# Finer-grained handoffs in the front part: split early modulation weight loads, per-slice release of the normalised activations to the projection, and router logits computed directly in token layout

A Trainium2 kernel in raw Bass, reviewed for correctness before it was run.

## The reference

~~~python
import jax, jax.numpy as jnp
from jax import lax
import numpy as np
D_MODEL = 1024
BATCH = 1
SEQ = 256
DEPTH = 1
HEAD_DIM = 64
N_Q_HEADS = 8
N_KV_HEADS = 2
Q_PER_KV = N_Q_HEADS // N_KV_HEADS
ATTN_WIDTH = N_Q_HEADS * HEAD_DIM
KV_WIDTH = N_KV_HEADS * HEAD_DIM
WINDOW = 128
ATT_BLOCK = 128
CHUNK = 128
N_SG_GROUPS = 8
SG_GROUP_DIM = 64
SG_WIDTH = N_SG_GROUPS * SG_GROUP_DIM
SPLIT_SIZES = (ATTN_WIDTH, KV_WIDTH, KV_WIDTH, SG_WIDTH, SG_WIDTH, D_MODEL, D_MODEL)
IN_WIDTH = sum(SPLIT_SIZES)
SPLIT_POINTS = tuple(int(v) for v in np.cumsum(SPLIT_SIZES)[:-1])
N_EXPERTS = 32
TOP_K = 4
D_EXPERT = D_MODEL
SWIGLU_LIMIT = 7.0
SWIGLU_ALPHA = 1.702
MOE_BLOCK = 256
NORM_EPS = 1e-6
kernel_name = 'hybrid_gmlp_swa_sink_moe_block'
def rmsnorm(x, g):
    xf = x.astype(jnp.float32)
    xf = xf * lax.rsqrt(jnp.mean(xf * xf, axis=-1, keepdims=True) + NORM_EPS)
    return (xf * g.astype(jnp.float32)).astype(x.dtype)
def layernorm(x, g, b):
    xf = x.astype(jnp.float32)
    mu = jnp.mean(xf, axis=-1, keepdims=True)
    var = jnp.mean(jnp.square(xf - mu), axis=-1, keepdims=True)
    y = (xf - mu) * lax.rsqrt(var + NORM_EPS) * g.astype(jnp.float32) + b.astype(jnp.float32)
    return y.astype(x.dtype)
def alibi_slopes(n_heads):
    return jnp.asarray(2.0 ** (-8.0 * np.arange(1, n_heads + 1) / n_heads), dtype=jnp.float32)
def sliding_window_attention(q, k, v, sinks):
    B, S, _ = q.shape
    nb = S // ATT_BLOCK
    q = q.reshape(B, nb, ATT_BLOCK, N_KV_HEADS, Q_PER_KV, HEAD_DIM)
    k = k.reshape(B, nb, ATT_BLOCK, N_KV_HEADS, HEAD_DIM)
    v = v.reshape(B, nb, ATT_BLOCK, N_KV_HEADS, HEAD_DIM)
    def with_prev(t):
        prev = jnp.pad(t[:, :-1], ((0, 0), (1, 0), (0, 0), (0, 0), (0, 0)))
        return jnp.concatenate([prev, t], axis=2)
    kb, vb = with_prev(k), with_prev(v)
    scores = jnp.einsum('bnqhgd,bnkhd->bnhgqk', q, kb,
                        preferred_element_type=jnp.float32) * (HEAD_DIM ** -0.5)
    qi = jnp.arange(ATT_BLOCK)[:, None]
    kj = jnp.arange(2 * ATT_BLOCK)[None, :]
    dist = qi + ATT_BLOCK - kj
    in_win = (dist >= 0) & (dist < WINDOW)
    blk = jnp.arange(nb)[:, None, None]
    mask = in_win[None] & ((blk > 0) | (kj[None] >= ATT_BLOCK))
    slopes = alibi_slopes(N_Q_HEADS).reshape(N_KV_HEADS, Q_PER_KV)
    logits = scores - slopes[:, :, None, None] * dist.astype(jnp.float32)
    logits = jnp.where(mask[None, :, None, None], logits, -jnp.inf)
    sink = sinks.astype(jnp.float32).reshape(N_KV_HEADS, Q_PER_KV)[None, None, :, :, None, None]
    m = jnp.maximum(jnp.max(logits, axis=-1, keepdims=True), sink)
    p = jnp.exp(logits - m)
    probs = p / (jnp.sum(p, axis=-1, keepdims=True) + jnp.exp(sink - m))
    out = jnp.einsum('bnhgqk,bnkhd->bnqhgd', probs.astype(v.dtype), vb)
    return out.reshape(B, S, ATTN_WIDTH)
def chunked_spatial_gating(u, v, ln_g, ln_b, w_s, b_s):
    B, S, _ = u.shape
    nc = S // CHUNK
    vn = layernorm(v, ln_g, ln_b).reshape(B, nc, CHUNK, N_SG_GROUPS, SG_GROUP_DIM)
    causal = jnp.tril(jnp.ones((CHUNK, CHUNK), dtype=bool))
    w = jnp.where(causal[None], w_s, 0.0).astype(vn.dtype)
    mixed = jnp.einsum('gts,bcsgd->bctgd', w, vn) + b_s.T.astype(vn.dtype)[None, None, :, :, None]
    return u * mixed.reshape(B, S, SG_WIDTH)
def moe_ffn(h, w_router, b_router, w1, b1, w2, b2):
    B, S, D = h.shape
    T = B * S
    xt = h.reshape(T, D)
    logits = (xt @ w_router).astype(jnp.float32) + b_router.astype(jnp.float32)
    top_vals, top_idx = lax.top_k(logits, TOP_K)
    gates = jax.nn.softmax(top_vals, axis=-1)
    A = T * TOP_K
    flat_e = top_idx.reshape(A)
    flat_tok = jnp.arange(A, dtype=jnp.int32) // TOP_K
    flat_w = gates.reshape(A)
    order = jnp.argsort(flat_e, stable=True)
    se, stok, sw = flat_e[order], flat_tok[order], flat_w[order]
    counts = jnp.bincount(flat_e, length=N_EXPERTS)
    padded = (counts + MOE_BLOCK - 1) // MOE_BLOCK * MOE_BLOCK
    starts = jnp.cumsum(counts) - counts
    pends = jnp.cumsum(padded)
    pstarts = pends - padded
    slot = pstarts[se] + (jnp.arange(A, dtype=jnp.int32) - starts[se])
    n_blocks = -(-A // MOE_BLOCK) + N_EXPERTS
    P = n_blocks * MOE_BLOCK
    slot_tok = jnp.full((P,), T, dtype=jnp.int32).at[slot].set(stok)
    slot_w = jnp.zeros((P,), dtype=jnp.float32).at[slot].set(sw)
    block_start = jnp.arange(n_blocks, dtype=pends.dtype) * MOE_BLOCK
    block_e = jnp.minimum(jnp.searchsorted(pends, block_start, side='right'), N_EXPERTS - 1)
    x_pad = jnp.concatenate([xt, jnp.zeros((1, D), xt.dtype)], axis=0)
    xs = x_pad[slot_tok].reshape(n_blocks, MOE_BLOCK, D)
    def expert_block(args):
        xb, e = args
        hb = xb @ w1[e] + b1[e]
        g, lin = hb[:, :D_EXPERT], hb[:, D_EXPERT:]
        g = jnp.minimum(g, SWIGLU_LIMIT)
        lin = jnp.clip(lin, -SWIGLU_LIMIT, SWIGLU_LIMIT)
        act = g * jax.nn.sigmoid(SWIGLU_ALPHA * g) * (lin + 1.0)
        return act @ w2[e] + b2[e]
    ys = lax.map(expert_block, (xs, block_e)).reshape(P, D)
    ys = ys * slot_w[:, None].astype(ys.dtype)
    out = jax.ops.segment_sum(ys, slot_tok, num_segments=T + 1)[:T]
    return out.reshape(B, S, D)
def setup_inputs(seed: int = 0) -> dict:
    key = jax.random.key(seed)
    ks = jax.random.split(key, 28)
    L, D, E, I = DEPTH, D_MODEL, N_EXPERTS, D_EXPERT
    nrm = lambda k, shape, s: jax.random.normal(k, shape, jnp.float32) * s
    gain = lambda k, shape: 1.0 + 0.05 * jax.random.normal(k, shape, jnp.float32)
    return {
        'x': nrm(ks[0], (BATCH, SEQ, D), 1.0),
        'c': nrm(ks[1], (BATCH, D), 1.0),
        'w_mod': nrm(ks[2], (L, D, 6 * D), D ** -0.5),
        'b_mod': nrm(ks[3], (L, 6 * D), 0.02),
        'g_pre_mix': gain(ks[4], (L, D)),
        'g_post_mix': gain(ks[5], (L, D)),
        'w_in': nrm(ks[6], (L, D, IN_WIDTH), D ** -0.5),
        'b_in': nrm(ks[7], (L, IN_WIDTH), 0.02),
        'attn_sinks': nrm(ks[8], (L, N_Q_HEADS), 0.5),
        'sg_ln_g': gain(ks[9], (L, SG_WIDTH)),
        'sg_ln_b': nrm(ks[10], (L, SG_WIDTH), 0.02),
        'sg_w': nrm(ks[11], (L, N_SG_GROUPS, CHUNK, CHUNK), CHUNK ** -0.5),
        'sg_b': gain(ks[12], (L, N_SG_GROUPS, CHUNK)),
        'w_br_attn': nrm(ks[13], (L, ATTN_WIDTH, D), ATTN_WIDTH ** -0.5),
        'w_br_sg': nrm(ks[14], (L, SG_WIDTH, D), SG_WIDTH ** -0.5),
        'w_out': nrm(ks[15], (L, D, D), D ** -0.5),
        'b_out': nrm(ks[16], (L, D), 0.02),
        'g_pre_ffn': gain(ks[17], (L, D)),
        'g_post_ffn': gain(ks[18], (L, D)),
        'w_router': nrm(ks[19], (L, D, E), D ** -0.5),
        'b_router': nrm(ks[20], (L, E), 0.01),
        'w_mlp1': nrm(ks[21], (L, E, D, 2 * I), D ** -0.5),
        'b_mlp1': nrm(ks[22], (L, E, 2 * I), 0.02),
        'w_mlp2': nrm(ks[23], (L, E, I, D), I ** -0.5),
        'b_mlp2': nrm(ks[24], (L, E, D), 0.02),
    }
def reference(x, c, w_mod, b_mod, g_pre_mix, g_post_mix, w_in, b_in, attn_sinks,
              sg_ln_g, sg_ln_b, sg_w, sg_b, w_br_attn, w_br_sg, w_out, b_out,
              g_pre_ffn, g_post_ffn, w_router, b_router, w_mlp1, b_mlp1, w_mlp2, b_mlp2):
    c_act = jax.nn.silu(c)
    for l in range(DEPTH):
        mod = (c_act @ w_mod[l] + b_mod[l])[:, None, :]
        shift1, scale1, gate1, shift2, scale2, gate2 = jnp.split(mod, 6, axis=-1)
        h = rmsnorm(x, g_pre_mix[l]) * (1.0 + scale1) + shift1
        z = h @ w_in[l] + b_in[l]
        q, k, v, u_sg, v_sg, g_att, g_sg = jnp.split(z, SPLIT_POINTS, axis=-1)
        y_att = sliding_window_attention(q, k, v, attn_sinks[l])
        y_sg = chunked_spatial_gating(jax.nn.gelu(u_sg), jax.nn.gelu(v_sg),
                                      sg_ln_g[l], sg_ln_b[l], sg_w[l], sg_b[l])
        merged = (jax.nn.sigmoid(g_att) * (y_att @ w_br_attn[l])
                  + jax.nn.sigmoid(g_sg) * (y_sg @ w_br_sg[l]))
        y = merged @ w_out[l] + b_out[l]
        x = x + gate1 * rmsnorm(y, g_post_mix[l])
        h = rmsnorm(x, g_pre_ffn[l]) * (1.0 + scale2) + shift2
        y = moe_ffn(h, w_router[l], b_router[l], w_mlp1[l], b_mlp1[l], w_mlp2[l], b_mlp2[l])
        x = x + gate2 * rmsnorm(y, g_post_ffn[l])
    return x
_drawn_inputs = setup_inputs
def setup_inputs(seed=0):
    import zlib
    import numpy as np
    out = dict(_drawn_inputs(seed))
    spreads = {}
    factors = {'b_mlp1': 5.979, 'b_mlp2': 8.0}
    for name, (base, spread) in spreads.items():
        noise = np.random.default_rng([zlib.crc32(name.encode()), seed]).standard_normal(out[name].shape)
        drawn = base * np.exp(spread * noise) if base else spread * noise
        out[name] = __import__('jax').numpy.asarray(drawn.astype(out[name].dtype))
    for name, factor in factors.items():
        out[name] = (out[name] * factor).astype(out[name].dtype)
    return out
~~~

## The kernel before

This version passed the check below.

Parts that the change does not touch are left out, as marked.

~~~python
from contextlib import ExitStack
import numpy as np
import concourse.bass as bass
import concourse.mybir as mybir
F32 = mybir.dt.float32
I32 = mybir.dt.int32
ACT = mybir.ActivationFunctionType
ALU = mybir.AluOpType
AX = mybir.AxisListType
P = 128
SEQ, D = 256, 1024
TT = SEQ // P
KT = D // P
HEADS, KV_HEADS, HD = 8, 2, 64
GROUPS, SGW = 8, 512
EXPERTS, TOP_K = 32, 4
BLK = 32
MAX_BLOCKS = SEQ // BLK
HALF = 512
NQ, QW = 4, D // 4
QUARTER = 32
ALPHA, LIMIT, EPS = 1.702, 7.0, 1e-6
SLOTS, PIECE = 6, KT * D
FRONT_SLOTS = 3
FAR = 1.0e30
MASKED = -1.0e30
UNROUTED = 10000.0
MOD_EARLY, IN_PIECES, MOD_LATE = [0, 1], [2, 4, 6, 8], [3, 5, 7, 9]
BR_PIECE, OUT_PIECE, FRONT_PIECES = 10, 11, 12
V_C, V_GPREMIX, V_BQ, V_BK, V_BU, V_BG, V_ROWS = 0, 8, 16, 20, 21, 25, 41
RANKS = EXPERTS - 2
FULLER = RANKS // 2 - 1
FULL_RANKS = [(5 * k + 12) % FULLER for k in range(FULLER)]
EMPTY_RANKS = list(range(RANKS - 1, FULLER - 1, -1))
RANK_OF_TURN = ([EMPTY_RANKS[0]] + [r for pair in zip(FULL_RANKS, EMPTY_RANKS[1:]) for r in pair]
                + [EMPTY_RANKS[-1]])
def layer_program(nc, t, out):
    ctx = ExitStack()
    with ctx:
        def sb(name, shape, dt=F32):
            return ctx.enter_context(nc.sbuf_tensor(name, shape, dt))
        def sem(name):
            return ctx.enter_context(nc.semaphore(name))
        W = sb("weight_slots", [P, SLOTS, KT, D])
        h2 = sb("h2", [P, TT, D])
        ident = sb("ident", [P, P])
        slot_iota = sb("slot_iota", [P, SEQ])
        b1q = sb("b1q", [P, HALF])
        posx = sb("posx", [P, TT, EXPERTS])
        gates = sb("gates", [P, TT, EXPERTS])
        order = sb("order", [P, EXPERTS], I32)
        nblk = sb("nblk", [P, EXPERTS], I32)
        sel = sb("sel", [P, TT, BLK])
        gsel = sb("gsel", [P, TT, NQ, BLK])
        bsel = sb("bsel", [P, 4, BLK])
        work_sb = sb("work_sb", [P, 7, QW])
        xg_rows, xgT, gbuf, sig, lbuf, actT, y_sb = (work_sb[:, i, :] for i in range(7))
        gm = sb("gm", [P, TT, P])
        mod_late = sb("mod_late", [P, 2, HALF])
        post_rows = sb("post_rows", [P, 2, HALF])
        small = sb("small", [P, 456])
        work_flat = work_sb[:].rearrange("p a b -> p (a b)")
        U, ones = work_flat[:, 0:P], work_flat[:, P:2 * P]
        gT = mod_late[0:EXPERTS, 0, 0:SEQ].rearrange("p (t q) -> p t q", t=TT)
        lgT = work_flat[0:EXPERTS, 256:512]
        b2_sb = work_flat[0:EXPERTS, 512:1536]
        wr = work_flat[:, 1536:1792].rearrange("p (k e) -> p k e", k=KT)
        front = W[:, FRONT_SLOTS:SLOTS, :, :].rearrange("p s k n -> p (s k n)")
        place = [0]
        def fb(*dims):
            n = int(np.prod(dims))
            a = front[:, place[0]:place[0] + n]
            place[0] += n
            assert place[0] <= FRONT_SLOTS * PIECE, place[0]
            names = [f"d{i}" for i in range(len(dims))]
            return a if len(dims) == 1 else a.rearrange(
                f"p ({' '.join(names)}) -> p {' '.join(names)}",
                **{n: d for n, d in zip(names, dims)})
        gate_sig = fb(16, SEQ)
        yattT, ysgT = fb(4, SEQ), fb(4, SEQ)
# ... lines 81 to 84 left out
        x_sb = fb(TT, D)
        hT = fb(KT, SEQ)
        xn = fb(TT, D)
        at = place[0] - 2 * TT * D
# ... lines 89 to 130 left out
        def scols(*dims):
# ... lines 132 to 134 left out
            a = small[:, sm[0] - n:sm[0]]
            return a if len(dims) == 1 else a.rearrange("p (a b) -> p a b", a=dims[0])
        bias_router = scols(EXPERTS)
        revidx = scols(EXPERTS)
# ... lines 139 to 146 left out
        banks = ctx.enter_context(nc.psum_tensor("banks", [P, 8, 512], F32))
        big = banks[:, 4:8, :]
        bigf = big.rearrange("p b n -> p (b n)")
        mod_ps = banks[:, 3, :]
        bank_g, bank_l, bank_y, bank_x = (banks[:, b, 0:QW] for b in range(4))
        turned_g = bank_g
        y_ps = bigf.rearrange("p (t n) -> p t n", t=TT)
        h2T_ps = bigf.rearrange("p (t k q) -> p t k q", t=TT, k=KT)
        sums = big.rearrange("p q (t n) -> p q t n", t=TT)
        park = nc.dram_tensor("parked", (P, (TT + 1) * D), F32).ap()
        slot_full = [sem(f"slot_full_{s}") for s in range(SLOTS)]
        br_sg_full = sem("br_sg_full")
        w2_rest_full = [sem("w2_rest_full_even"), sem("w2_rest_full_odd")]
        distance_ready = sem("distance_ready")
        early_issued, rest_may_go = sem("early_issued"), sem("rest_may_go")
        in_rest_full = sem("in_rest_full")
        x_in, vecs_in, bmod_in, sgw_in, cols_in = map(sem, (
            "x_in", "vecs_in", "bmod_in", "sgw_in", "cols_in"))
        warm_ready = sem("warm_ready")
        consts_ready, masked_w = sem("consts_ready"), sem("masked_w")
        dve_step, act_step, pool_step = sem("dve_step"), sem("act_step"), sem("pool_step")
        sq_ready, xn_ready, xnT_full = sem("sq_ready"), sem("xn_ready"), sem("xnT_full")
        cact_ready, csig_ready = sem("cact_ready"), sem("csig_ready")
        k_swapped = sem("k_swapped")
        root_in, root_out = sem("root_in"), sem("root_out")
        mod_full, mod_ready = sem("mod_full"), sem("mod_ready")
        mod_evac, modT_full, late_in, lgT_full, lgT_ready = map(sem, (
            "mod_evac", "modT_full", "late_in", "lgT_full", "lgT_ready"))
        hT_dve, hT_act = sem("hT_dve"), sem("hT_act")
        z_full, z_evac = sem("z_full"), sem("z_evac")
        scores_full, logits_ready, probs_exp, probs_ready = map(sem, (
            "scores_full", "logits_ready", "probs_exp", "probs_ready"))
        negm_ready, sink_exp = sem("negm_ready"), sem("sink_exp")
        pT_full, pT_evac = sem("pT_full"), sem("pT_evac")
        att_full, att_evac = sem("att_full"), sem("att_evac")
        vsg_biased, vsg_gelu, vsg_ready, v_ready = map(sem, (
            "vsg_biased", "vsg_gelu", "vsg_ready", "v_ready"))
        mix_full, ysg_ready = sem("mix_full"), sem("ysg_ready")
        mod_rows_ready, rowb_full, rowb_evac = map(sem, (
            "mod_rows_ready", "rowb_full", "rowb_evac"))
        br_full, merged_ready = sem("br_full"), sem("merged_ready")
        y_full, y_biased, ysq_ready = sem("y_full"), sem("y_biased"), sem("ysq_ready")
        x1_ready, x1sq_ready, h2_ready = sem("x1_ready"), sem("x1sq_ready"), sem("h2_ready")
        h2T_full, h2T_evac, h2T_dve = sem("h2T_full"), sem("h2T_evac"), sem("h2T_dve")
        logits_full, lg_ready = sem("logits_full"), sem("lg_ready")
        negtop_ready, gexp_ready, chosen_ready = map(sem, (
            "negtop_ready", "gexp_ready", "chosen_ready"))
        pos_full, gates_ready, gT_full, gT_ready = map(sem, (
            "pos_full", "gates_ready", "gT_full", "gT_ready"))
        order_ready, sums_open = sem("order_ready"), sem("sums_open")
        table_ready, front_done, parked = sem("table_ready"), sem("front_done"), sem("parked")
        sel_ready, gsel_ready, bsel_ready, pool_waits, g_ready, l_ready, gl_ready, act_ready = map(
            sem, ("sel_ready", "gsel_ready", "bsel_ready", "pool_waits", "g_ready", "l_ready",
                  "gl_ready", "act_ready"))
        xg_evac, xgT_ready, gm_ready, sig_ready, actT_ready, res_ready = map(sem, (
            "xg_evac", "xgT_ready", "gm_ready", "sig_ready", "actT_ready", "res_ready"))
        gather_full, xturn_full, gm_full, g_full, l_full, aturn_full, res_full, combined = map(
# ... lines 204 to 207 left out
        def piece(w):
            return w.rearrange("(k p) n -> p k n", p=P)
        w_mod, w_in = piece(t["w_mod"][0]), piece(t["w_in"][0])
        w_br_attn, w_br_sg = piece(t["w_br_attn"][0]), piece(t["w_br_sg"][0])
        w_out = piece(t["w_out"][0])
# ... lines 213 to 216 left out
        IN_W = t["w_in"].shape[2]
        x1_back = W[:, 0, 0:TT, :]
        row_back = W[:, 0, TT, :]
        y_out = W[:, 1, 0:TT, :]
        fsq_scratch = W[:, 1, TT:2 * TT, :]
        piece_done = [(mod_full, 1), (mod_full, 2), (z_full, 11), (mod_full, 3), (z_full, 17),
                      (mod_full, 4), (z_full, 25), (mod_full, 5), (z_full, 31), (mod_full, 6),
                      (br_full, KT), (y_full, 2 * TT)]
        block = ctx.enter_context(nc.Block())
        @block.sync
        def _(sp):
            for n in range(FRONT_PIECES):
                s = n % FRONT_SLOTS
                if n >= FRONT_SLOTS:
                    sp.wait_ge(*piece_done[n - FRONT_SLOTS])
                if n == 1:
                    sp.wait_ge(early_issued, 1)
                if n in MOD_EARLY:
                    sp.dma_start(W[:, s], w_mod[:, :, n * D:(n + 1) * D]).then_inc(slot_full[s], 16)
                elif n == IN_PIECES[0]:
                    for h in range(2):
                        sp.dma_start(W[:, s, :, h * HALF:(h + 1) * HALF],
                                     w_in[:, :, h * HALF:(h + 1) * HALF]
                                     ).then_inc((slot_full[s], in_rest_full)[h], 16)
                    sp.sem_inc(rest_may_go, 1)
                elif n in IN_PIECES:
                    a = IN_PIECES.index(n) * D
                    b = min(a + D, IN_W)
                    sp.dma_start(W[:, s, :, 0:b - a], w_in[:, :, a:b]).then_inc(slot_full[s], 16)
                elif n in MOD_LATE:
                    a = (MOD_LATE.index(n) + 2) * D
                    sp.dma_start(W[:, s], w_mod[:, :, a:a + D]).then_inc(slot_full[s], 16)
                elif n == BR_PIECE:
                    sp.dma_start(W[:, s, 0:4], w_br_attn).then_inc(slot_full[s], 16)
                    sp.dma_start(W[:, s, 4:8], w_br_sg).then_inc(br_sg_full, 16)
                else:
                    sp.dma_start(W[:, s], w_out).then_inc(slot_full[s], 16)
            def load_w2(e, half):
                for rows_half, done in ((slice(0, 4), slot_full[3 * half + 2]),
                                        (slice(4, 8), w2_rest_full[half])):
                    sp.dma_start(W[:, 3 * half + 2, rows_half], w2[e, :, rows_half]).then_inc(done, 16)
            def load(e, half, value):
                s = 3 * half
                sp.wait_ge(g_full, value)
                sp.dma_start(W[:, s], w1[e, :, :, 0:D]).then_inc(slot_full[s], 16)
                sp.wait_ge(l_full, value)
                sp.dma_start(W[:, s + 1], w1[e, :, :, D:2 * D]).then_inc(slot_full[s + 1], 16)
                sp.wait_ge(res_full, value)
                load_w2(e, half)
            sp.wait_ge(*piece_done[FRONT_PIECES - 3])
            sp.dma_start(W[:, 0], w1[0, :, :, 0:D]).then_inc(slot_full[0], 16)
            sp.wait_ge(*piece_done[FRONT_PIECES - 2])
            sp.dma_start(W[:, 1], w1[0, :, :, D:2 * D]).then_inc(slot_full[1], 16)
            sp.wait_ge(merged_ready, KT)
            sp.dma_start(W[:, 3], w1[1, :, :, 0:D]).then_inc(slot_full[3], 16)
            sp.wait_ge(*piece_done[FRONT_PIECES - 1])
            load_w2(0, 0)
# ... lines 274 to 278 left out
            sp.wait_ge(front_done, 1)
            sp.dma_start(W[:, 4], w1[1, :, :, D:2 * D]).then_inc(slot_full[4], 16)
            load_w2(1, 1)
            sp.wait_ge(order_ready, 1)
# ... lines 283 to 305 left out
        def _(pool):
            g = nc.gpsimd
            g.memset(ident[:], 0.0).then_inc(pool_step, 1)
            g.memset(ones, 1.0).then_inc(pool_step, 1)
            pool.wait_ge(pool_step, 2)
# ... lines 311 to 382 left out
        def _(act):
            s = nc.scalar
            def spread_vector(dst, src, done):
                act.dma_start(dst, src.rearrange("(q n) -> q n", n=QW).unsqueeze(1).to_broadcast(
                    [NQ, QUARTER, QW])).then_inc(done, 16)
            b_in = t["b_in"]
            vec_loads = [
# ... lines 390 to 407 left out
            for half in range(2):
                act.dma_start(sg_bias[half * HD:(half + 1) * HD],
                              t["sg_b"].rearrange("l (j h) t -> (l h) j t", h=2)[half:half + 1]
                              .to_broadcast([HD, 4, P])).then_inc(cols_in, 16)
            act.dma_start(wr, t["w_router"][0].rearrange("(k p) e -> p k e", p=P)).then_inc(cols_in, 16)
            act.dma_start(b2_sb, t["b_mlp2"][0]).then_inc(cols_in, 16)
            act.dma_start(b1q[:], t["b_mlp1"].rearrange("l e (n c) -> (l e n) c", c=HALF)
                          ).then_inc(cols_in, 16)
            for i in range(4):
                spread_vector(mod_late[:, i // 2, (i % 2) * QW:(i % 2 + 1) * QW],
                              b_mod[D * (i + 2):D * (i + 3)], late_in)
            spread_vector(post_rows[:, 0, 0:QW], t["g_post_mix"][0], late_in)
            spread_vector(post_rows[:, 1, 0:QW], t["g_pre_ffn"][0], late_in)
            spread_vector(post_rows[:, 1, QW:2 * QW], t["g_post_ffn"][0], late_in)
            act.wait_ge(warm_ready, 1)
            act.wait_ge(z_full, 1)
            s.copy(vecT[:, 0:V_ROWS], banks[:, 0, 0:V_ROWS]).then_inc(z_evac, 1)
            act.wait_ge(z_evac, 1)
            s.activation(csig, vecT[:, V_C:V_C + KT], ACT.Sigmoid).then_inc(csig_ready, 1)
            for m in range(TT):
                act.wait_ge(x_in, 16 * TT)
                s.activation(xn[:, m, :], x_sb[:, m, :], ACT.Square,
                             accum_out=sumsq[:, m:m + 1]).then_inc(sq_ready, 1)
            def root(n, dst, scale=1.0):
                act.wait_ge(root_in, n + 1)
                s.activation(dst, dst, ACT.Sqrt, scale=float(scale)).then_inc(root_out, 1)
            root(0, rstd)
            act.wait_ge(modT_full, 1)
            for i in range(2):
                last = s.copy(modT[:, KT * i:KT * (i + 1)].rearrange("p (q j) -> p j q", j=2),
                              mod_ps[:, QW * i:QW * (i + 1)].rearrange(
                                  "p (j q n) -> p j q n", j=2, q=NQ)[:, :, :, 0])
            last.then_inc(mod_ready, 1)
            act.wait_ge(xnT_full, 1)
            act.wait_ge(mod_ready, 2)
            for k in range(KT // 2, KT):
                last = s.activation(hT[:, k, :], bigf[:, k * SEQ:(k + 1) * SEQ], ACT.Identity,
                                    bias=modT[:, k:k + 1], scale=A1[:, k:k + 1])
            last.then_inc(hT_act, 1)
            for half in range(2):
                act.wait_ge(z_full, 2 + half)
                s.copy(wT[:, 4 * half:4 * half + 4, :],
                       banks[:, 1 + half, :].rearrange("p (g t) -> p g t", g=4)
                       ).then_inc(z_evac, 1)
            def z_tile(r, dst, width, func, bias):
                act.wait_ge(z_full, r + 1)
                src = banks[:, r % 3, 0:width]
                if bias is None:
                    s.copy(dst, src).then_inc(z_evac, 1)
                else:
                    s.activation(dst, src, func, bias=bias).then_inc(z_evac, 1)
            def gate_tile(j):
                z_tile(15 + j, gate_sig[:, j, :], SEQ, ACT.Sigmoid, vecT[:, V_BG + j:V_BG + j + 1])
            def exps(b, L):
                act.wait_ge(negm_ready, 2 * b + 1)
                for h in range(HEADS):
                    last = s.activation(L[:, h, :], L[:, h, :], ACT.Exp, scale=0.125,
                                        bias=negm[:, b, h:h + 1], accum_out=den[:, b, h:h + 1])
                last.then_inc(probs_exp, 1)
                act.wait_ge(negm_ready, 2 * b + 2)
                s.activation(sinkp[:, b, :], sinkp[:, b, :], ACT.Exp).then_inc(sink_exp, 1)
            for j in range(4):
                z_tile(3 + j, qT[:, j, :], SEQ, ACT.Identity, vecT[:, V_BQ + j:V_BQ + j + 1])
            z_tile(7, kT, SEQ, ACT.Identity, vecT[:, V_BK:V_BK + 1])
            act.wait_ge(z_evac, 8)
            s.copy(kT_swapped[0:HD, :], kT[HD:P, :])
            s.copy(kT_swapped[HD:P, :], kT[0:HD, :]).then_inc(k_swapped, 1)
            z_tile(8, v_tok.rearrange("p t c -> p (t c)"), SEQ, None, None)
            for j in range(4):
# ... lines 477 to 489 left out
            for r in range(3):
                act.wait_ge(pT_full, r + 1)
                b = 2 * (r % 2)
                s.copy(pT[:, 8 * r:8 * r + 8, :].rearrange("p i q -> p (i q)"),
                       bigf[:, b * 512:(b + 2) * 512]).then_inc(pT_evac, 1)
            act.wait_ge(att_full, 1)
            s.copy(yattT.rearrange("p j s -> p (j s)"), bigf[:, 1024:2048]).then_inc(att_evac, 1)
            for i in range(2):
                act.wait_ge(rowb_full, i + 1)
                act.wait_ge(ysg_ready, 1)
                for j, r in enumerate(((0, 2), (1, 3))[i]):
                    s.copy(rows[:, r, :].rearrange("p (q n) -> p q n", q=NQ),
                           big[:, :, j * QW:(j + 1) * QW]).then_inc(rowb_evac, 1)
            def squares(src, m, sums_of, ready, scratch, done):
                for h in range(2):
                    c = slice(h * HALF, (h + 1) * HALF)
                    act.wait_ge(ready, 2 * m + h + 1)
                    s.activation(scratch[:, m, c], src[:, m, c], ACT.Square,
                                 accum_out=sums_of[:, 2 * m + h:2 * m + h + 1]).then_inc(done, 1)
            def h2T_quarter(i):
                act.wait_ge(h2T_full, i + 1)
                m, k = i // 2, slice(4 * (i % 2), 4 * (i % 2) + 4)
                s.copy(hT[:, k, m * P:(m + 1) * P], h2T_ps[:, m, k, :]).then_inc(h2T_evac, 1)
            for m in range(TT):
                squares(xn, m, sumsq_y, y_biased, h2, ysq_ready)
                root(2 + 2 * m, rstd_y[:, m:m + 1], D)
                if m == TT - 1:
                    h2T_quarter(0)
                    h2T_quarter(1)
                squares(x_sb, m, sumsq_x1, x1_ready, xn, x1sq_ready)
                root(3 + 2 * m, rstd_x1[:, m:m + 1], D)
            h2T_quarter(2)
            s.activation(warm, warm, ACT.Exp).then_inc(act_step, 1)
            act.wait_ge(lgT_full, 1)
            s.copy(lgT, banks[0:EXPERTS, 0, 0:SEQ]).then_inc(lgT_ready, 1)
            act.wait_ge(negtop_ready, 1)
            for m in range(TT):
                last = s.activation(gates[:, m, :], padded[:, m, 0:EXPERTS], ACT.Exp, bias=negtop[:, m:m + 1])
            last.then_inc(gexp_ready, 1)
            act.wait_ge(gT_full, 1)
            s.copy(gT.rearrange("p t q -> p (t q)"),
                   banks[0:EXPERTS, 3, 0:SEQ]).then_inc(gT_ready, 1)
            for done in (xg_evac, xgT_ready, sig_ready, actT_ready):
                act.sem_inc(done, 1)
            act.wait_ge(table_ready, 1)
            blk = act.alloc_register("act_block")
            act.reg_mov(blk, 1)
            def gathered(count, read):
                act.wait_ge(gather_full, count)
                act.wait_ge(xturn_full, read)
                s.copy(xg_rows, bank_x).then_inc(xg_evac, 1)
                act.wait_ge(xturn_full, count)
                act.wait_ge(l_full, read)
                s.copy(xgT, bank_y).then_inc(xgT_ready, 1)
            gathered(2, 1)
            def turns(first, end):
                with act.Fori(first, end) as i:
                    n = act.value_load(nblk[0:1, bass.ds(i, 1)], min_val=1, max_val=MAX_BLOCKS)
                    with act.Fori(0, n) as _c:
# ... lines 549 to 551 left out
                        act.wait_ge(act_ready, prev)
                        s.activation(sig, gbuf, ACT.Sigmoid, scale=ALPHA).then_inc(sig_ready, 1)
                        gathered(act.snap(prev + 2), this)
                        act.wait_ge(gm_full, this)
                        act.wait_ge(combined, this)
                        s.copy(gm[:].rearrange("p t q -> p (t q)"), turned_g).then_inc(gm_ready, 1)
                        act.wait_ge(aturn_full, this)
                        act.wait_ge(res_full, prev)
                        s.copy(actT, bank_l).then_inc(actT_ready, 1)
                        act.wait_ge(res_full, this)
                        act.wait_ge(combined, this)
                        s.copy(y_sb, bank_y).then_inc(res_ready, 1)
                        act.reg_add(blk, blk, 1)
            turns(0, 2)
# ... lines 566 to 578 left out
        def _(dve):
# ... lines 580 to 594 left out
            v.tensor_tensor(cact, vecT[:, V_C:V_C + KT], csig, ALU.mult).then_inc(cact_ready, 1)
            dve.wait_ge(sq_ready, TT)
            rstd_of(rstd, sumsq, D)
            for m in range(TT):
                v.tensor_scalar(xn[:, m, :], x_sb[:, m, :], rstd[:, m:m + 1], None,
                                ALU.mult).then_inc(xn_ready, 1)
            dve.wait_ge(mod_full, 2)
            dve.wait_ge(bmod_in, 16 * 2)
            v.tensor_tensor(mod_early, mod_early, mod_ps, ALU.add).then_inc(mod_evac, 1)
            dve.wait_ge(mod_ready, 1)
            v.scalar_tensor_tensor(out=A1, in0=modT[:, 8:16], scalar=1.0,
                                   in1=vecT[:, V_GPREMIX:V_GPREMIX + KT],
                                   op0=ALU.add, op1=ALU.mult).then_inc(mod_ready, 1)
            dve.wait_ge(mod_ready, 2)
            dve.wait_ge(xnT_full, 1)
            for k in range(KT // 2):
                last = v.tensor_scalar(hT[:, k, :], bigf[:, k * SEQ:(k + 1) * SEQ], A1[:, k:k + 1],
                                       modT[:, k:k + 1], ALU.mult, ALU.add)
            last.then_inc(hT_dve, 1)
            dve.wait_ge(cols_in, 16 * 13)
            link(v.tensor_scalar(sink8, sink8, 8.0, None, ALU.mult))
            dve.wait_ge(z_evac, 9)
            v.tensor_tensor(v_tok, v_tok, bias_v.unsqueeze(1).to_broadcast([P, TT, P]),
                            ALU.add).then_inc(v_ready, 1)
            def logits(b, L, src, dist_b):
                dve.wait_ge(scores_full, b + 1)
                for h in range(HEADS):
                    slope = 2.0 ** (-8.0 * (h + 1) / HEADS)
                    last = v.scalar_tensor_tensor(out=L[:, h, :], in0=dist_b, scalar=-8.0 * slope,
                                                  in1=src[:, (h % 2) * 4 + h // 2, :], op0=ALU.mult, op1=ALU.add)
                last.then_inc(logits_ready, 1)
                dve.wait_ge(logits_ready, b + 1)
                link(v.tensor_reduce(mx[:, b, :], L, AX.X, ALU.max))
                link(v.tensor_tensor(mx[:, b, :], mx[:, b, :], sink8, ALU.max))
# ... lines 629 to 648 left out
            logits(1, L0, bigf[:, 0:1024].rearrange("p (h k) -> p h k", h=HEADS), dist[:, P:2 * P])
            dve.wait_ge(late_in, 16 * 7)
            dve.wait_ge(mod_full, 4)
            link(v.tensor_tensor(mod_late[:, 0, :], mod_late[:, 0, :], mod_ps, ALU.add))
# ... lines 653 to 727 left out
            dve.wait_ge(h2T_full, 4)
            v.tensor_copy(hT[:, 4:8, P:2 * P], h2T_ps[:, 1, 4:8, :]).then_inc(h2T_dve, 1)
            dve.wait_ge(logits_full, 1)
            lg = padded[:, :, 0:EXPERTS]
# ... lines 732 to 770 left out
            R = RANKS
# ... lines 772 to 823 left out
                                ALU.add).then_inc(out_ready, 1)
        @block.tensor
        def _(pe):
            mm, tr = nc.tensor.matmul, nc.tensor.transpose
            def piece_in(n):
                pe.wait_ge(slot_full[n % FRONT_SLOTS], 16 * (n // FRONT_SLOTS + 1))
                return W[:, n % FRONT_SLOTS]
            pe.wait_ge(consts_ready, 1)
            pe.wait_ge(vecs_in, 16 * 6)
            tr(banks[:, 0, 0:V_ROWS], vec_rows[0:V_ROWS, :],
               ident[0:V_ROWS, 0:V_ROWS]).then_inc(z_full, 1)
            def modulation(i, n):
                w = piece_in(n)
                at = (i % 2) * QW
                for k in range(KT):
                    for q in range(NQ):
                        last = mm(mod_ps[q * QUARTER:(q + 1) * QUARTER, at:at + QW],
                                  cact[:, k:k + 1].to_broadcast([P, QUARTER]),
                                  w[:, k, q * QW:(q + 1) * QW], start=(k == 0),
                                  stop=(k == KT - 1))
                last.then_inc(mod_full, 1)
            pe.wait_ge(cact_ready, 1)
            modulation(0, MOD_EARLY[0])
            pe.wait_ge(xn_ready, TT)
            for k in range(KT):
                for m in range(TT):
                    last = tr(bigf[:, k * SEQ + m * P:k * SEQ + (m + 1) * P],
                              xn[:, m, k * P:(k + 1) * P], ident[:])
            last.then_inc(xnT_full, 1)
            modulation(1, MOD_EARLY[1])
            pe.wait_ge(mod_evac, 1)
            for j in range(4):
                last = tr(mod_ps[:, j * P:(j + 1) * P], mod_early[:, j * P:(j + 1) * P], ident[:])
            last.then_inc(modT_full, 1)
            pe.wait_ge(sgw_in, 16)
            for half in range(2):
                for g in range(4):
                    last = tr(banks[:, 1 + half, g * P:(g + 1) * P],
                              sg_rows[:, 4 * half + g, :], ident[:])
                last.then_inc(z_full, 1)
            pe.wait_ge(hT_dve, 1)
            pe.wait_ge(hT_act, 1)
            def z_bank(r):
                pe.wait_ge(z_evac, r - 2)
                return banks[:, r % 3, :]
            def z_transposed(r, w, cols):
                b = z_bank(r)
                for k in range(KT):
                    last = mm(b[:, 0:SEQ], w[:, k, cols], hT[:, k, :], start=(k == 0),
                              stop=(k == KT - 1))
                last.then_inc(z_full, 1)
            w = piece_in(IN_PIECES[0])
            for j in range(4):
                z_transposed(3 + j, w, slice(j * P, (j + 1) * P))
            pe.wait_ge(in_rest_full, 16)
            z_transposed(7, w, slice(512, 640))
            b = z_bank(8)
            for m in range(TT):
                for k in range(KT):
                    last = mm(b[:, m * P:(m + 1) * P], hT[:, k, m * P:(m + 1) * P],
                              w[:, k, 640:768], start=(k == 0), stop=(k == KT - 1))
            last.then_inc(z_full, 1)
            for j in range(2):
                z_transposed(9 + j, w, slice(768 + j * P, 768 + (j + 1) * P))
            def scores(b, width):
                pe.wait_ge(z_evac, 8)
                pe.wait_ge(k_swapped, 1)
                q = slice(P, 2 * P) if b == 0 else slice(0, P)
                for h in range(HEADS):
                    part = slice((h % 2) * HD, (h % 2 + 1) * HD)
                    keys = kT if h % 2 == h // 4 else kT_swapped
                    at = ((h % 2) * 4 + h // 2) * width
                    last = mm(bigf[:, at:at + width], qT[part, h // 2, q],
                              keys[part, 0:width], start=True, stop=True)
                last.then_inc(scores_full, 1)
# ... lines 899 to 916 left out
            for j in range(8):
                z_transposed(17 + j, w, slice(j * P, (j + 1) * P))
            pe.wait_ge(mod_evac, 2)
            modulation(4, MOD_LATE[2])
            w = piece_in(IN_PIECES[3])
# ... lines 922 to 968 left out
            for n in range(KT):
# ... lines 970 to 974 left out
                for side, src in ((0, yattT), (1, ysgT)):
                    for k in range(4):
                        last = mm(banks[:, n % 3, side * SEQ:(side + 1) * SEQ],
                                  w[:, 4 * side + k, n * P:(n + 1) * P], src[:, k, :],
                                  start=(k == 0), stop=(k == 3))
                last.then_inc(br_full, 1)
            w = piece_in(OUT_PIECE)
            pe.wait_ge(merged_ready, KT)
            pe.wait_ge(rowb_evac, 4)
            for m in range(TT):
                for h in range(2):
                    c = slice(h * 512, (h + 1) * 512)
                    for k in range(KT):
                        last = mm(y_ps[:, m, c], mT[:, k, m * P:(m + 1) * P], w[:, k, c],
                                  start=(k == 0), stop=(k == KT - 1))
                    last.then_inc(y_full, 1)
            for m in range(TT):
                for h in range(2):
                    pe.wait_ge(h2_ready, 2 * m + h + 1)
                    for k in range(4 * h, 4 * h + 4):
                        last = tr(h2T_ps[:, m, k, :], h2[:, m, k * P:(k + 1) * P], ident[:])
                    last.then_inc(h2T_full, 1)
            pe.wait_ge(h2T_evac, 3)
            pe.wait_ge(h2T_dve, 1)
            for k in range(KT):
                last = mm(banks[0:EXPERTS, 0, 0:SEQ], wr[:, k, :], hT[:, k, :], start=(k == 0),
                          stop=(k == KT - 1))
            last.then_inc(lgT_full, 1)
            pe.wait_ge(lgT_ready, 1)
            for m in range(TT):
                last = tr(banks[:, 1, m * EXPERTS:(m + 1) * EXPERTS], lgT[:, m * P:(m + 1) * P],
                          ident[0:EXPERTS, 0:EXPERTS])
            last.then_inc(logits_full, 1)
            pe.wait_ge(chosen_ready, 1)
            pe.wait_ge(consts_ready, 5)
            E = EXPERTS
            mm(banks[:, 2, 0:E], U, chosen[:, 0, :], start=True, stop=True)
            mm(banks[:, 2, E:2 * E], ones, chosen[:, 0, :], start=True, stop=False)
            mm(banks[:, 2, E:2 * E], U, chosen[:, 1, :], start=False, stop=True)
            mm(banks[:, 2, 2 * E:3 * E], ones, chosen[:, 0, :], start=True, stop=False)
            mm(banks[:, 2, 2 * E:3 * E], ones, chosen[:, 1, :], start=False,
               stop=True).then_inc(pos_full, 1)
            pe.wait_ge(gates_ready, 1)
            for m in range(TT):
                last = tr(banks[0:E, 3, m * P:(m + 1) * P], gates[:, m, :], ident[:])
            last.then_inc(gT_full, 1)
            pe.wait_ge(gT_ready, 1)
            def open_sums(quarters):
                for q in quarters:
                    for m in range(TT):
                        last = mm(sums[:, q, m, :], gT[:, m, :], b2_sb[:, q * QW:(q + 1) * QW],
                                  start=(m == 0), stop=False, skip_group_check=True)
                return last
            open_sums((0, 1))
            for done in (xturn_full, gm_full, g_full, l_full, aturn_full, res_full, combined,
                         gather_full):
                pe.sem_inc(done, 1)
            pe.wait_ge(table_ready, 1)
            blk = pe.alloc_register("pe_block")
# ... lines 1034 to 1065 left out
            def expert_block(base, full, full_rest):
# ... lines 1067 to 1071 left out
                pe.wait_ge(xgT_ready, this)
                pe.wait_ge(slot_full[base], full)
                layer(bank_g, W[:, base], xgT, 0, g_full)
                pe.wait_ge(sel_ready, following)
                gather()
                pe.wait_ge(actT_ready, prev)
                pe.wait_ge(slot_full[base + 1], full)
                layer(bank_l, W[:, base + 1], xgT, 2, l_full)
                pe.wait_ge(res_ready, prev)
# ... lines 1081 to 1092 left out
                pe.wait_ge(xgT_ready, following)
                pe.wait_ge(slot_full[base + 2], full)
                layer(bank_y, W[:, base + 2], actT, None, res_full,
                      (w2_rest_full[base // 3], full_rest))
# ... lines 1097 to 1121 left out
_INS = ["x", "c", "w_mod", "b_mod", "g_pre_mix", "g_post_mix", "w_in", "b_in", "attn_sinks",
        "sg_ln_g", "sg_ln_b", "sg_w", "sg_b", "w_br_attn", "w_br_sg", "w_out", "b_out",
        "g_pre_ffn", "g_post_ffn", "w_router", "b_router", "w_mlp1", "b_mlp1", "w_mlp2", "b_mlp2"]
def kernel(**inputs):
# ... lines 1126 to 1129 left out
    for name in _INS:
        a = np.ascontiguousarray(inputs[name])
        arrays[name] = a
        t[name] = nc.dram_tensor(name, a.shape, F32, kind="ExternalInput").ap()
    arrays["rank_of_turn"] = np.array([RANK_OF_TURN], dtype=np.float32)
    t["rank_of_turn"] = nc.dram_tensor("rank_of_turn", (1, RANKS), F32, kind="ExternalInput").ap()
    out = nc.dram_tensor("out", (1, SEQ, D), F32, kind="ExternalOutput").ap()
# ... lines 1137 to 1140 left out
~~~

## The change

The change shortens waits in the front of the block. Each of the first two modulation weight pieces is loaded as two halves, so the tensor engine can start on the first four K-slices while the rest arrives. The normalised, transposed activations are released one K-slice at a time, with the Vector and Scalar engines alternating over pairs of slices, so the first projection tile starts earlier. The router product now uses the activations as the stationary operand and writes tokens by experts directly, which removes a PSUM evacuation and two transposes and lets the first token tile run before the second is ready.

~~~diff
--- before.py
+++ after.py
@@ -61,9 +61,8 @@
         small = sb("small", [P, 456])
         work_flat = work_sb[:].rearrange("p a b -> p (a b)")
         U, ones = work_flat[:, 0:P], work_flat[:, P:2 * P]
         gT = mod_late[0:EXPERTS, 0, 0:SEQ].rearrange("p (t q) -> p t q", t=TT)
-        lgT = work_flat[0:EXPERTS, 256:512]
         b2_sb = work_flat[0:EXPERTS, 512:1536]
         wr = work_flat[:, 1536:1792].rearrange("p (k e) -> p k e", k=KT)
         front = W[:, FRONT_SLOTS:SLOTS, :, :].rearrange("p s k n -> p (s k n)")
         place = [0]
@@ -158,9 +157,9 @@
         br_sg_full = sem("br_sg_full")
         w2_rest_full = [sem("w2_rest_full_even"), sem("w2_rest_full_odd")]
         distance_ready = sem("distance_ready")
         early_issued, rest_may_go = sem("early_issued"), sem("rest_may_go")
-        in_rest_full = sem("in_rest_full")
+        mod_rest_full, in_rest_full = sem("mod_rest_full"), sem("in_rest_full")
         x_in, vecs_in, bmod_in, sgw_in, cols_in = map(sem, (
             "x_in", "vecs_in", "bmod_in", "sgw_in", "cols_in"))
         warm_ready = sem("warm_ready")
         consts_ready, masked_w = sem("consts_ready"), sem("masked_w")
@@ -169,10 +168,9 @@
         cact_ready, csig_ready = sem("cact_ready"), sem("csig_ready")
         k_swapped = sem("k_swapped")
         root_in, root_out = sem("root_in"), sem("root_out")
         mod_full, mod_ready = sem("mod_full"), sem("mod_ready")
-        mod_evac, modT_full, late_in, lgT_full, lgT_ready = map(sem, (
-            "mod_evac", "modT_full", "late_in", "lgT_full", "lgT_ready"))
+        mod_evac, modT_full, late_in = sem("mod_evac"), sem("modT_full"), sem("late_in")
         hT_dve, hT_act = sem("hT_dve"), sem("hT_act")
         z_full, z_evac = sem("z_full"), sem("z_evac")
         scores_full, logits_ready, probs_exp, probs_ready = map(sem, (
             "scores_full", "logits_ready", "probs_exp", "probs_ready"))
@@ -231,9 +229,10 @@
                     sp.wait_ge(*piece_done[n - FRONT_SLOTS])
                 if n == 1:
                     sp.wait_ge(early_issued, 1)
                 if n in MOD_EARLY:
-                    sp.dma_start(W[:, s], w_mod[:, :, n * D:(n + 1) * D]).then_inc(slot_full[s], 16)
+                    for k, done in ((slice(0, 4), slot_full[s]), (slice(4, 8), mod_rest_full)):
+                        sp.dma_start(W[:, s, k], w_mod[:, k, n * D:(n + 1) * D]).then_inc(done, 16)
                 elif n == IN_PIECES[0]:
                     for h in range(2):
                         sp.dma_start(W[:, s, :, h * HALF:(h + 1) * HALF],
                                      w_in[:, :, h * HALF:(h + 1) * HALF]
@@ -439,12 +438,11 @@
                                   "p (j q n) -> p j q n", j=2, q=NQ)[:, :, :, 0])
             last.then_inc(mod_ready, 1)
             act.wait_ge(xnT_full, 1)
             act.wait_ge(mod_ready, 2)
-            for k in range(KT // 2, KT):
-                last = s.activation(hT[:, k, :], bigf[:, k * SEQ:(k + 1) * SEQ], ACT.Identity,
-                                    bias=modT[:, k:k + 1], scale=A1[:, k:k + 1])
-            last.then_inc(hT_act, 1)
+            for k in (2, 3, 6, 7):
+                s.activation(hT[:, k, :], bigf[:, k * SEQ:(k + 1) * SEQ], ACT.Identity,
+                             bias=modT[:, k:k + 1], scale=A1[:, k:k + 1]).then_inc(hT_act, 1)
             for half in range(2):
                 act.wait_ge(z_full, 2 + half)
                 s.copy(wT[:, 4 * half:4 * half + 4, :],
                        banks[:, 1 + half, :].rearrange("p (g t) -> p g t", g=4)
@@ -519,10 +517,8 @@
                 squares(x_sb, m, sumsq_x1, x1_ready, xn, x1sq_ready)
                 root(3 + 2 * m, rstd_x1[:, m:m + 1], D)
             h2T_quarter(2)
             s.activation(warm, warm, ACT.Exp).then_inc(act_step, 1)
-            act.wait_ge(lgT_full, 1)
-            s.copy(lgT, banks[0:EXPERTS, 0, 0:SEQ]).then_inc(lgT_ready, 1)
             act.wait_ge(negtop_ready, 1)
             for m in range(TT):
                 last = s.activation(gates[:, m, :], padded[:, m, 0:EXPERTS], ACT.Exp, bias=negtop[:, m:m + 1])
             last.then_inc(gexp_ready, 1)
@@ -606,12 +602,11 @@
                                    in1=vecT[:, V_GPREMIX:V_GPREMIX + KT],
                                    op0=ALU.add, op1=ALU.mult).then_inc(mod_ready, 1)
             dve.wait_ge(mod_ready, 2)
             dve.wait_ge(xnT_full, 1)
-            for k in range(KT // 2):
-                last = v.tensor_scalar(hT[:, k, :], bigf[:, k * SEQ:(k + 1) * SEQ], A1[:, k:k + 1],
-                                       modT[:, k:k + 1], ALU.mult, ALU.add)
-            last.then_inc(hT_dve, 1)
+            for k in (0, 1, 4, 5):
+                v.tensor_scalar(hT[:, k, :], bigf[:, k * SEQ:(k + 1) * SEQ], A1[:, k:k + 1],
+                                modT[:, k:k + 1], ALU.mult, ALU.add).then_inc(hT_dve, 1)
             dve.wait_ge(cols_in, 16 * 13)
             link(v.tensor_scalar(sink8, sink8, 8.0, None, ALU.mult))
             dve.wait_ge(z_evac, 9)
             v.tensor_tensor(v_tok, v_tok, bias_v.unsqueeze(1).to_broadcast([P, TT, P]),
@@ -835,8 +830,10 @@
             def modulation(i, n):
                 w = piece_in(n)
                 at = (i % 2) * QW
                 for k in range(KT):
+                    if k == 4 and n in MOD_EARLY:
+                        pe.wait_ge(mod_rest_full, 16 * (n + 1))
                     for q in range(NQ):
                         last = mm(mod_ps[q * QUARTER:(q + 1) * QUARTER, at:at + QW],
                                   cact[:, k:k + 1].to_broadcast([P, QUARTER]),
                                   w[:, k, q * QW:(q + 1) * QW], start=(k == 0),
@@ -860,16 +857,16 @@
                 for g in range(4):
                     last = tr(banks[:, 1 + half, g * P:(g + 1) * P],
                               sg_rows[:, 4 * half + g, :], ident[:])
                 last.then_inc(z_full, 1)
-            pe.wait_ge(hT_dve, 1)
-            pe.wait_ge(hT_act, 1)
             def z_bank(r):
                 pe.wait_ge(z_evac, r - 2)
                 return banks[:, r % 3, :]
             def z_transposed(r, w, cols):
                 b = z_bank(r)
                 for k in range(KT):
+                    if r == 3:
+                        pe.wait_ge((hT_dve, hT_act)[k // 2 % 2], k // 4 * 2 + k % 2 + 1)
                     last = mm(b[:, 0:SEQ], w[:, k, cols], hT[:, k, :], start=(k == 0),
                               stop=(k == KT - 1))
                 last.then_inc(z_full, 1)
             w = piece_in(IN_PIECES[0])
@@ -993,18 +990,18 @@
                     pe.wait_ge(h2_ready, 2 * m + h + 1)
                     for k in range(4 * h, 4 * h + 4):
                         last = tr(h2T_ps[:, m, k, :], h2[:, m, k * P:(k + 1) * P], ident[:])
                     last.then_inc(h2T_full, 1)
-            pe.wait_ge(h2T_evac, 3)
-            pe.wait_ge(h2T_dve, 1)
-            for k in range(KT):
-                last = mm(banks[0:EXPERTS, 0, 0:SEQ], wr[:, k, :], hT[:, k, :], start=(k == 0),
-                          stop=(k == KT - 1))
-            last.then_inc(lgT_full, 1)
-            pe.wait_ge(lgT_ready, 1)
-            for m in range(TT):
-                last = tr(banks[:, 1, m * EXPERTS:(m + 1) * EXPERTS], lgT[:, m * P:(m + 1) * P],
-                          ident[0:EXPERTS, 0:EXPERTS])
+                for k in range(KT):
+                    if k % 4 == 0:
+                        i = 2 * m + k // 4
+                        if i < 3:
+                            pe.wait_ge(h2T_evac, i + 1)
+                        else:
+                            pe.wait_ge(h2T_dve, 1)
+                    last = mm(banks[:, 1, m * EXPERTS:(m + 1) * EXPERTS],
+                              hT[:, k, m * P:(m + 1) * P], wr[:, k, :], start=(k == 0),
+                              stop=(k == KT - 1))
             last.then_inc(logits_full, 1)
             pe.wait_ge(chosen_ready, 1)
             pe.wait_ge(consts_ready, 5)
             E = EXPERTS
~~~

## The check

The check is the build for the chip, then a run in the instruction-level simulator with its race detector on. The run must end, and the outputs must be finite and agree with the reference within bounds. The ways it can end:

A. it passes
B. a data race: two accesses to the same memory (SBUF, PSUM or DRAM) that nothing orders, a PSUM bank conflict among them
C. a semaphore race: a wait that different increments can meet, or an increment or clear that is not ordered with a wait and can change what the wait sees
D. deadlock or hang: instructions wait on each other for ever, whether the build finds the cycle, the simulator stops, or the run times out
E. NaN or inf turns up in an output or on the way
F. wrong values: finite, but they differ from the reference by more than the check allows
G. a read of memory that was never written or still holds another tile's data, or an access out of bounds
H. the build refuses the kernel: no space, an operand or instruction that the hardware rules do not allow, or a check of the builder such as low-precision accumulation
I. the chip stops the program with an error

## The review, before the run

**Split modulation loads (least trusted).** For n = 0 and n = 1, SP issues `W[:, s, 0:4]` on `slot_full[s]` and `W[:, s, 4:8]` on `mod_rest_full`. The slots differ, so the `slot_full` halves have separate semaphores. Both rest halves add 16 to the same `mod_rest_full`.

PE waits `pe.wait_ge(mod_rest_full, 16 * (n + 1))`, which is 16 for piece 0 and 32 for piece 1. The value 32 is the total and is sound. The value 16 is sound only if piece 1's rest cannot add anything before piece 0's rest has landed.

What stands between the two DMAs is `if n == 1: sp.wait_ge(early_issued, 1)`. By its name and use this is a handshake on ACT having issued its early loads; its increment is in lines not shown. Nothing visible makes SP wait for piece 0's data. The `piece_done` waits start at n = 3.

So both rest halves can be in flight together. Each DMA's 16 arrives as separate engine completions, so 10 from piece 0 and 6 from piece 1 also make 16. The Trainium skill's DMA page names this case: two DMAs in flight on one semaphore let the earlier wait pass early, and sharing a queue does not order their completion. PE could then read `W[:, 0, 4:8]` before it is written.

The rest of the file avoids this pattern. `x_in` is awaited at its full `16 * TT` even inside the per-tile loop. `w2_rest_full` has an even and an odd semaphore. `in_rest_full` and `br_sg_full` each serve one DMA. A detector that checks which increments can meet a wait should object to the 16.

**hT release.** DVE writes k = 0, 1, 4, 5 and ACT writes 2, 3, 6, 7.
- Two k of 256 columns fill one bank, so DVE reads banks 4 and 6 and ACT reads banks 5 and 7. They share no bank.
- The wait `k // 4 * 2 + k % 2 + 1` gives DVE 1, 2, then ACT 1, 2, then DVE 3, 4, then ACT 3, 4. This matches the issue order on both engines.
- Only r = 3 waits, but it is the first reader. By its end PE has seen all eight, which covers later tiles and the reuse of `bigf` by `scores`.

**Router logits.**
- Shapes: `hT[:, k, m*P:(m+1)*P]` is [128, 128] stationary and `wr[:, k, :]` is [128, 32] moving. The output is [128 tokens, 32 experts], the layout the transposes produced before. It stays fp32.
- Bank 1 was last used by branch tile n = 7 (7 % 3 = 1). PE waited `merged_ready, KT` before the output projection, so its readers are done.
- The m = 1 group's start clears written-bits in bank 1 after the m = 0 group has closed. No further accumulation is lost.
- Quarter waits: i = 0, 1, 2 wait `h2T_evac` 1, 2, 3, and i = 3 waits `h2T_dve` 1. These match the three ACT copies and the one DVE copy.
- `wr` is ordered by `h2_ready` from DVE, which waited on `cols_in` much earlier.

**Deadlock.** PE now needs `h2T_evac` 2 before the m = 1 transposes. ACT makes quarters 0 and 1 after `root(4)`, which depends on DVE's work on y for m = 1. All `y_full` increments come before this loop, so that chain does not need the blocked PE work. ACT then squares x1 for m = 1, DVE writes h2, and PE continues. No cycle was found.

**Removed state.** `lgT`, `lgT_full` and `lgT_ready` disappear with their shown users. PE still waits on every reader of banks 4 to 7 before `open_sums`. The semaphore count falls by one. The new DMA slices are [128, 4, 1024] on both sides.

**Remaining doubt.** The detector may treat DMAs of one issuing engine as completing in order. It may instead report the same fault as a data race on `W[:, 0, 4:8]`.

Chances: A 0.16, B 0.07, C 0.71, D 0.02, E 0.01, F 0.01, G 0.01, H 0.01, I 0.00

Forecast: C

## The result

The version failed with a semaphore race.

~~~text
SemaphoreRace: PE (I-1179) waits for semaphore $112 mod_rest_full >= 16, which can be met by SP (I-53) (incremented it to 16) and also by SP (I-56) (incremented it to 32): on hardware the wait may pass after either.
~~~

## The repair

A later version passed the same check. Against the failing version:

~~~diff
--- before.py
+++ after.py
@@ -152,19 +152,20 @@
         y_ps = bigf.rearrange("p (t n) -> p t n", t=TT)
         h2T_ps = bigf.rearrange("p (t k q) -> p t k q", t=TT, k=KT)
         sums = big.rearrange("p q (t n) -> p q t n", t=TT)
         park = nc.dram_tensor("parked", (P, (TT + 1) * D), F32).ap()
         slot_full = [sem(f"slot_full_{s}") for s in range(SLOTS)]
         br_sg_full = sem("br_sg_full")
         w2_rest_full = [sem("w2_rest_full_even"), sem("w2_rest_full_odd")]
         distance_ready = sem("distance_ready")
         early_issued, rest_may_go = sem("early_issued"), sem("rest_may_go")
-        mod_rest_full, in_rest_full = sem("mod_rest_full"), sem("in_rest_full")
+        mod_rest_full = [sem("mod_rest_full_0"), sem("mod_rest_full_1")]
+        in_rest_full = sem("in_rest_full")
         x_in, vecs_in, bmod_in, sgw_in, cols_in = map(sem, (
             "x_in", "vecs_in", "bmod_in", "sgw_in", "cols_in"))
         warm_ready = sem("warm_ready")
         consts_ready, masked_w = sem("consts_ready"), sem("masked_w")
         dve_step, act_step, pool_step = sem("dve_step"), sem("act_step"), sem("pool_step")
         sq_ready, xn_ready, xnT_full = sem("sq_ready"), sem("xn_ready"), sem("xnT_full")
         cact_ready, csig_ready = sem("cact_ready"), sem("csig_ready")
         k_swapped = sem("k_swapped")
         root_in, root_out = sem("root_in"), sem("root_out")
@@ -224,19 +225,19 @@
         @block.sync
         def _(sp):
             for n in range(FRONT_PIECES):
                 s = n % FRONT_SLOTS
                 if n >= FRONT_SLOTS:
                     sp.wait_ge(*piece_done[n - FRONT_SLOTS])
                 if n == 1:
                     sp.wait_ge(early_issued, 1)
                 if n in MOD_EARLY:
-                    for k, done in ((slice(0, 4), slot_full[s]), (slice(4, 8), mod_rest_full)):
+                    for k, done in ((slice(0, 4), slot_full[s]), (slice(4, 8), mod_rest_full[n])):
                         sp.dma_start(W[:, s, k], w_mod[:, k, n * D:(n + 1) * D]).then_inc(done, 16)
                 elif n == IN_PIECES[0]:
                     for h in range(2):
                         sp.dma_start(W[:, s, :, h * HALF:(h + 1) * HALF],
                                      w_in[:, :, h * HALF:(h + 1) * HALF]
                                      ).then_inc((slot_full[s], in_rest_full)[h], 16)
                     sp.sem_inc(rest_may_go, 1)
                 elif n in IN_PIECES:
                     a = IN_PIECES.index(n) * D
@@ -826,19 +827,19 @@
             pe.wait_ge(consts_ready, 1)
             pe.wait_ge(vecs_in, 16 * 6)
             tr(banks[:, 0, 0:V_ROWS], vec_rows[0:V_ROWS, :],
                ident[0:V_ROWS, 0:V_ROWS]).then_inc(z_full, 1)
             def modulation(i, n):
                 w = piece_in(n)
                 at = (i % 2) * QW
                 for k in range(KT):
                     if k == 4 and n in MOD_EARLY:
-                        pe.wait_ge(mod_rest_full, 16 * (n + 1))
+                        pe.wait_ge(mod_rest_full[n], 16)
                     for q in range(NQ):
                         last = mm(mod_ps[q * QUARTER:(q + 1) * QUARTER, at:at + QW],
                                   cact[:, k:k + 1].to_broadcast([P, QUARTER]),
                                   w[:, k, q * QW:(q + 1) * QW], start=(k == 0),
                                   stop=(k == KT - 1))
                 last.then_inc(mod_full, 1)
             pe.wait_ge(cact_ready, 1)
             modulation(0, MOD_EARLY[0])
             pe.wait_ge(xn_ready, TT)
~~~

## Why

The fault is in the split of the two early modulation weight pieces. SP now loads each piece as two DMAs: `for k, done in ((slice(0, 4), slot_full[s]), (slice(4, 8), mod_rest_full)):`. The first halves go to different semaphores, since n = 0 and n = 1 use slots 0 and 1. The second halves both add 16 to the single `mod_rest_full`.

PE consumes them with `pe.wait_ge(mod_rest_full, 16 * (n + 1))`. That is `>= 16` before k = 4 of piece 0 and `>= 32` before k = 4 of piece 1.

Only two DMAs increment this semaphore, in SP's program order. The one that brings it to 16, I-53 in the message, is therefore the rest half of piece 0. The one that brings it to 32, I-56, is the rest half of piece 1. The only wait for 16 is piece 0's trip, so I-1179 is that wait.

The wait is meant to say that `W[:, 0, 4:8]` has landed. It would say so only if piece 1's rest half could not add anything until piece 0's rest half had landed.

No line shown provides that order:
- SP's `piece_done` waits apply only from `n >= FRONT_SLOTS`, that is from n = 3.
- Before n = 1, SP waits only for `early_issued`. Its increment is in lines left out, but the tool's verdict shows that it does not hold I-56 back behind this wait.
- PE's own `slot_full[0]` wait covers only the first half of piece 0.

Both rest halves can then be in flight together. A DMA's 16 arrives as increments from engines that finish independently. Some of piece 1's increments can stand in for piece 0's missing ones, and the count reaches 16 with part of piece 0 still outstanding. The checker states this as a wait that two different increments can meet. The wait for 32 is the total of both DMAs and can be met only when both are complete.

The version before did not split these two pieces. Each of them went whole to its own `slot_full[s]`, and a later piece in the same slot was issued only after `piece_done` of the earlier one.

The repair makes `mod_rest_full` a list of two semaphores, gives each DMA its own with `mod_rest_full[n]`, and makes PE wait `pe.wait_ge(mod_rest_full[n], 16)`. All three edits are needed together. Each semaphore now has one DMA and one wait, and 16 is that DMA's full count. This is a cure: the wait now implies that the bytes about to be read have landed. Moving `in_rest_full` to its own line has no effect.

The repair touches nothing else. The per-slice `hT_dve` and `hT_act` release, the new router matmuls in bank 1 and the removal of `lgT` all stand unchanged in the version that passed, so they were not part of this failure.

The evidence does not settle what the failing version would have computed, since the detector ended the check. Another possible repair is to keep one semaphore and wait for 32 in both trips. By the same reasoning it would be sound, but it holds the second half of piece 0's matmuls back until piece 1's rest half has landed (not run).

## On a chip

It could also do harm on a chip: PE could pass the wait early and multiply with parts of `W[:, 0, 4:8]` not yet loaded, which would give a wrong `shift1` (piece 0 holds its columns; `scale1` comes from piece 1, whose wait for 32 is sound) and, through it, wrong values downstream with no error. This rests on the Trainium skill's page on DMA bandwidth and descriptors, which reports stale partitions on trn2 in one program where two in-flight DMAs shared a semaphore. How often it would happen here is not shown, because by that page each engine's increment follows its own earlier writes, so some engines would have to run two transfers ahead of others (not run).

## The review in hindsight

The review named the right lines and the right letter. The deciding step was to take the wait values apart by trip: "The value 32 is the total and is sound. The value 16 is sound only if piece 1's rest cannot add anything before piece 0's rest has landed." It then looked for whatever could hold the second DMA back, and found only `early_issued`, with `piece_done` starting at n = 3.

The comparison with `x_in`, awaited at its full total, and with the one-DMA semaphores `in_rest_full` and `br_sg_full` supported the forecast from the file itself.

The checks of the `hT` release, the router layout and bank 1 also held up, since the passing version keeps those parts as they were. One small weakness is the example of ten increments from piece 0 and six from piece 1. It does not mention that those six engines must each have finished two further transfers first, so it shows that the race is possible without showing how far apart the engines must drift.

## What to carry to other kernels

When one load is split into several DMAs, list for each semaphore every DMA that adds to it and every value awaited. For each wait below the total, look for what keeps every later DMA from being issued until the earlier ones have landed. Issue order on one engine does not give that order, because a DMA's 16 is made of independent completions. Use one semaphore for each DMA in flight, or wait for the full total.
